# A change to a kernel

A Trainium2 kernel in Tile. Each change is traced through the code before it is run; then its result is given, and at the end why.

## The inputs

From the reference program:

~~~python
D_MODEL = 1024
BATCH = 1
SEQ = 1024
DEPTH = 1
DEC_BATCH = 1
DEC_SEQ = 32
PAST_LEN = 1024
CHUNK = 64
D_MIX = D_MODEL
D_CONV = D_MIX // 2
CONV_WIDTH = 31
CONV_BUF = CONV_WIDTH - 1
D_HGRN = D_MIX - D_CONV
HGRN_HEADS = 4
HGRN_DK = D_HGRN // HGRN_HEADS
HGRN_DV = D_HGRN // HGRN_HEADS
D_IN = 2 * D_CONV + 4 * D_HGRN
SPLITS = (D_CONV, 2 * D_CONV, 2 * D_CONV + D_HGRN, 2 * D_CONV + 2 * D_HGRN, 2 * D_CONV + 3 * D_HGRN)
N_MEM = 256
MEM_HEADS = 4
MEM_HEAD_DIM = D_MODEL // MEM_HEADS
D_FF = 2816
EPS = 1e-6
kernel_name = 'hymba_conformer_hgrn2_streaming_step'
_first_inputs = setup_inputs
~~~

The reference program's inputs, by name, type and shape:

~~~text
x_prompt: float32 [1, 1024, 1024]
x_sample: float32 [1, 32, 1024]
mem_prompt: float32 [1, 256, 1024]
state_conv: float32 [1, 1, 30, 512]
state_hgrn: float32 [1, 1, 4, 128, 128]
cache_mem_k: float32 [1, 1, 256, 4, 256]
cache_mem_v: float32 [1, 1, 256, 4, 256]
ffn1_norm: float32 [1, 1024]
ffn1_w_gate: float32 [1, 1024, 2816]
ffn1_w_up: float32 [1, 1024, 2816]
ffn1_w_down: float32 [1, 2816, 1024]
mix_norm: float32 [1, 1024]
w_in: float32 [1, 1024, 3072]
conv_dw: float32 [1, 31, 512]
conv_dw_b: float32 [1, 512]
conv_ln_g: float32 [1, 512]
conv_ln_b: float32 [1, 512]
hgrn_lb: float32 [2, 512]
hgrn_norm: float32 [1, 4, 128]
w_out: float32 [1, 1024, 1024]
mem_norm: float32 [1, 1024]
mem_wk: float32 [1, 1024, 1024]
mem_wv: float32 [1, 1024, 1024]
xattn_norm: float32 [1, 1024]
xattn_wq: float32 [1, 1024, 1024]
xattn_wo: float32 [1, 1024, 1024]
ffn2_norm: float32 [1, 1024]
ffn2_w_gate: float32 [1, 1024, 2816]
ffn2_w_up: float32 [1, 1024, 2816]
ffn2_w_down: float32 [1, 2816, 1024]
final_norm: float32 [1024]
~~~

## The kernel

This version passes the check below. Parts that the changes do not touch are left out, as marked.

~~~python
from contextlib import ExitStack
import concourse.bass as bass
import concourse.tile as tile
from concourse import mybir
from concourse.masks import make_identity
from concourse._compat import with_exitstack
F32 = mybir.dt.float32
F32R = mybir.dt.float32r
I32 = mybir.dt.int32
AF = mybir.ActivationFunctionType
ALU = mybir.AluOpType
AX = mybir.AxisListType
# ... lines 13 to 16 left out
KT = D // P
# ... lines 18 to 21 left out
NF = DFF // P
TH = 528
QB = TH // 2
KH = KT // 2
# ... lines 26 to 32 left out
NCT = DC // P
# ... lines 34 to 36 left out
BLK = ((0, 384), (384, 384), (768, 288))
# ... lines 38 to 45 left out
WARM = 12
BACK = 4
GATE = 1
AHEAD = 4
NJ = NF // 2
NM2 = KT // 2
# ... lines 52 to 57 stand in the diff
ORDERED = {mybir.EngineType.DVE, mybir.EngineType.PE}
@with_exitstack
def trunk(ctx: ExitStack, tc: tile.TileContext, a: dict, o: list):
    nc = tc.nc
    act, dve, pool, pe = nc.scalar, nc.vector, nc.gpsimd, nc.tensor
    (y_p, y_s, ncv_p, nhg_p, nmk, nmv, ncv_s, nhg_s) = o
    const = ctx.enter_context(tc.tile_pool(name="const", bufs=1))
    wpool = ctx.enter_context(tc.tile_pool(name="wpool", bufs=3))
    psum = {}
    dram = ctx.enter_context(tc.tile_pool(name="dram", bufs=1, space=DRAM))
# ... lines 68 to 92 left out
        for nm, n in part:
# ... lines 94 to 104 left out
    def other_vectors(sp):
# ... lines 106 to 121 left out
        dve.tensor_tensor(dd[:, 0, :], l0, mx, ALU.subtract)
        dve.tensor_tensor(dd[:, 1, :], l1, mx, ALU.subtract)
# ... lines 124 to 127 left out
        dve.tensor_scalar(noml, lb, 1.0, None, ALU.subtract)
# ... lines 129 to 134 left out
    def unit(src, d1):
        units.append((src, d1))
# ... lines 137 to 139 left out
    fast = set()
    def fetch():
        j = state["dma"]
        src, d1 = units[j]
# ... lines 144 to 153 left out
    def splits(n):
        return state["split"] < min(n, len(units)) and state["split"] not in fast
# ... lines 156 to 162 left out
    def w_now(i):
        while state["split"] <= i:
            split()
        return wsplit.pop(i)
    def split():
# ... lines 168 to 171 left out
        src, d1 = units[j]
        w = src.shape[1] * src.shape[2]
        hi = wpool.tile([P, 1024], F32R, tag="whi", name=f"whi{j}")[:, :w]
        lo = wpool.tile([P, 1024], F32R, tag="wlo", name=f"wlo{j}")[:, :w]
        act.activation(hi, t[:, :w], AF.Copy)
        dve.tensor_tensor(lo, t[:, :w], f32(hi), ALU.subtract)
        wsplit[j] = (hi.rearrange("p (a b) -> p a b", a=d1), lo.rearrange("p (a b) -> p a b", a=d1))
        state["split"] += 1
    def mm3(outs, lh, ll, rh, rl, start, stop):
        n = len(outs)
        for b in range(n):
            pe.matmul(outs[b], lh, rh[b], start=start, stop=False)
            pe.matmul(outs[b], lh, rl[b], start=False, stop=False)
        for b in range(n):
            pe.matmul(outs[b], ll, rh[b], start=False, stop=stop)
    side = []
    def bg(gen, rate=1.0, start=False):
        job = [gen, rate, 0.0]
        if start:
            next(gen)
        side.append(job)
        return job
    def tick():
        for job in list(side):
            job[2] += job[1]
            while job[2] >= 1.0:
                job[2] -= 1.0
                try:
                    next(job[0])
                except StopIteration:
                    side.remove(job)
                    break
    def drain(job):
        if job in side:
            for _ in job[0]:
                pass
            side.remove(job)
# ... lines 209 to 211 left out
    def chain_after(job, gen):
        while job in side:
            yield
        yield from gen
    def proj_steps(w, mcol, rhs, ks, name, by_block=False):
        hi, lo = w
        pt = [bank(f"{name}_{b}") for b in range(3)]
        outs = [pt[b][:, :BLK[b][1]] for b in range(3)]
        def steps():
            for bs in ((0,), (1,), (2,)) if by_block else ((0, 1, 2),):
                for i, (kw, kx) in enumerate(ks):
                    rr = [rhs(kx, b) for b in bs]
                    mm3([outs[b] for b in bs], hi[:, kw, mcol:mcol + P], lo[:, kw, mcol:mcol + P],
                        [x[0] for x in rr], [x[1] for x in rr], i == 0, i == len(ks) - 1)
                    yield
        return outs, steps()
# ... lines 228 to 242 left out
    def split_to(hi, lo, src, g=None):
        if g is None:
            act.activation(hi, src, AF.Copy)
            dve.tensor_tensor(lo, src, f32(hi), ALU.subtract)
        else:
            act.activation(hi, src, AF.Copy, scale=g)
            dve.scalar_tensor_tensor(lo, src, g, f32(hi), ALU.mult, ALU.subtract)
    def split_x(x, m, nm, sl=slice(0, T)):
# ... lines 251 to 266 left out
    def col_sums(src, width, pc, c0=0):
# ... lines 268 to 276 left out
    def diags(cs, c0, w):
        out, at_ = [], c0
        for c, o in cs:
# ... lines 280 to 284 left out
            out.append((dg[:, skip:skip + n], at_ - c0, n))
# ... lines 286 to 303 left out
    DORDER = ("a11", "s1", "s2", "s3", "a22", "s4", "a12")
    DSRC = {"a11": ((0, 0),), "s1": ((0, 1), (0, 0)), "s2": ((1, 1),), "s3": ((1, 1), (0, 1)), "a22": ((1, 0),),
            "s4": ((1, 1),), "a12": ((1, 0),)}
    def kp(w, c0, n):
        return w[0].rearrange("(k p) n -> p k n", p=P)[:, :, c0:c0 + n]
    def ffn_units(pre):
        up = []
# ... lines 311 to 317 stand in the diff
        for nm in DORDER:
            for u in range(NU):
                ids = []
                for r, c in DSRC[nm]:
                    parts, i, end = [], u * KT, min((u + 1) * KT, NJ * NM2)
                    while i < end:
                        mp, j = divmod(i, NJ)
                        n = min(end - i, NJ - j)
                        parts.append((i - u * KT, wd[r][:, j:j + n, (c * NM2 + mp) * P:(c * NM2 + mp + 1) * P]))
                        i += n
                    ids.append(unit(parts, end - u * KT))
                down[nm, u] = ids
                fast.update(ids)
        return up, down
    plan1 = ffn_units("ffn1")
    u_mem = {}
    for nm in ("mem_wk", "mem_wv"):
# ... lines 335 to 356 left out
    ORDER = ("a11", "s2", "s3", "a12", "s1", "a22", "s4")
    ORDER1 = ("a11", "a22", "a12", "s1", "s2", "s3", "s4")
    hd = dram.tile([len(DORDER), NJ, P, TH], F32, name="hd")
# ... lines 360 to 366 left out
    class Left:
        OWN = ("a11", "a12", "a22")
        LENT = {"s2": (0, 0), "s3": (KH, 0), "s1": (0, 1), "s4": (KH, 1)}
        def __init__(self, lp):
            self.lp, self.made, self.whole = lp, {}, set()
            self.slots = [(nm, k) for nm in ("a11", "s2", "s3", "s1", "a12", "s4")
                          for k in range(2 if nm == "a12" else KH)]
        def at(self, nm, k):
            if (nm, k) not in self.made:
                if nm in self.OWN:
                    t = own(self.lp, self.OWN.index(nm) * KH + k, [P, 2, TH], F32R, nm)
# ... lines 378 to 382 left out
        def put(self, nm, k, src):
# ... lines 384 to 386 left out
            dve.tensor_tensor(t[:, 1], src, f32(t[:, 0]), ALU.subtract)
            if k == KH - 1:
                self.whole.add(nm)
    class Blocks:
        def __init__(self, up, tp):
            self.gen, self.tp, self.made = self.make(up), tp, []
        def block(self, src):
            n = len(self.made)
            if n % 2 == 0:
                self.hi = wpool.tile([P, 1024], F32R, tag="whi", name="vhi")
                self.lo = wpool.tile([P, 1024], F32R, tag="wlo", name="vlo")
            sl = slice(n % 2 * 512, n % 2 * 512 + 512)
            hi, lo = self.hi[:, sl], self.lo[:, sl]
            act.activation(hi, src, AF.Copy)
            dve.tensor_tensor(lo, src, f32(hi), ALU.subtract)
            self.made.append((hi.rearrange("p (k n) -> p k n", k=KH), lo.rearrange("p (k n) -> p k n", k=KH)))
        def make(self, up):
            for i, (ja, jb) in enumerate(up):
                while state["dma"] < min(jb + 3, len(units)):
                    fetch()
                ra, rb = wraw.pop(ja), wraw.pop(jb)
                state["split"] = jb + 1
                b = {"a11": ra[:, :512], "a12": ra[:, 512:], "s4": rb[:, 512:]}
                b12, b22 = rb[:, :512], rb[:, 512:]
                def diff(nm, x, y):
                    b[nm] = self.tp.tile([P, 512], F32, tag="wt", name=f"b_{nm}", bufs=3)
                    dve.tensor_tensor(b[nm], x, y, ALU.subtract)
                for nm in ORDER if i else ORDER1:
                    if nm in ("s2", "a22") and "s1" not in b:
                        diff("s1", b12, b["a11"])
                        diff("s2", b22, b["s1"])
                    if nm == "a22":
                        diff("a22", b["s2"], b["a12"])
                    if nm == "s3":
                        diff("s3", b22, b12)
                    self.block(b[nm])
                    yield
        def ready(self, n):
# ... lines 425 to 435 stand in the diff
        def place(self, n):
            return self.left.at(*self.left.slots[n % (2 * NJ)])
        def split(self, n):
            while self.ns < min(n, self.n):
                self.load(self.ns + HRAW)
                t, s = self.raw.pop(self.ns), self.place(self.ns)
                self.ns += 1
                split_to(s[:, 0], s[:, 1], t)
            self.load(self.ns + HRAW)
    class DownBlocks:
        def __init__(self, down, lp):
            self.gen, self.lp, self.made = self.make(down), lp, []
        def make(self, down):
            keep = {}
            for nm in DORDER:
                for u in range(NU):
# ... lines 452 to 458 left out
                    if nm == "s1":
                        keep[u] = own(self.lp, 6 + u, [P, 2 * TH], F32, "keep")[:, :n * P]
                        dve.tensor_tensor(keep[u], raw[0], raw[1], ALU.subtract)
                        src = keep[u]
                    elif nm == "s2":
                        dve.tensor_tensor(keep[u], raw[0], keep[u], ALU.subtract)
                        src = keep[u]
                    elif nm == "s3":
                        dve.tensor_tensor(src, raw[0], raw[1], ALU.subtract)
                    elif nm == "a22":
                        dve.tensor_tensor(keep[u], keep[u], raw[0], ALU.subtract)
                        src = keep[u]
                    hi = wpool.tile([P, 1024], F32R, tag="whi", name="vhi")[:, :n * P]
                    lo = wpool.tile([P, 1024], F32R, tag="wlo", name="vlo")[:, :n * P]
                    act.activation(hi, src, AF.Copy)
                    dve.tensor_tensor(lo, src, f32(hi), ALU.subtract)
                    self.made.append((hi.rearrange("p (k n) -> p k n", k=n), lo.rearrange("p (k n) -> p k n", k=n)))
                    yield
        def ready(self, n):
            while len(self.made) < n and next(self.gen, 0) is None:
                pass
# ... lines 480 to 496 stand in the diff
                pe.matmul(outs[u], hi[:, k, :], A[:, 1, k, q], start=False, stop=False)
            for u in range(2):
# ... lines 499 to 510 stand in the diff
            for o, (tu, ru) in zip(outs, parts):
                if side:
# ... lines 513 to 524 stand in the diff
            def comb(nm, x, y, op, t=None):
                h[nm] = t if t is not None else self.tile(1)
                dve.tensor_tensor(h[nm], h[x], h[y], op)
                self.send(nm, j, h[nm])
            for b, nm in (((0, 0), "a11"), ((0, 1), "a12"), ((1, 1), "a22")):
                if key == b:
                    self.send(nm, j, h[key])
            if "s1" not in h and all(b in h for b in ((0, 0), (1, 0), (1, 1))):
                comb("s1", (1, 0), (1, 1), ALU.add)
                comb("s3", (0, 0), (1, 0), ALU.subtract, h[1, 0])
                comb("s2", "s1", (0, 0), ALU.subtract)
            if "s2" in h and (0, 1) in h:
                comb("s4", (0, 1), "s2", ALU.subtract)
                del self.h[j]
        def product(self, v, nm, pt, start=True):
            blocks = self.blocks
            blocks.ready(v + 1 + AHEAD)
            hi, lo = blocks.made[v]
            blocks.made[v] = None
            for k in range(KH):
                l = self.left.at(nm, k)
                kw = {"skip_group_check": True} if not start else {}
                for u in range(2):
                    o, q = pt[:, u, :QB], slice(u * QB, (u + 1) * QB)
                    pe.matmul(o, hi[:, k, :], l[:, 0, q], start=start and k == 0, stop=False, **kw)
                    pe.matmul(o, hi[:, k, :], l[:, 1, q], start=False, stop=False, **kw)
                for u in range(2):
                    o, q = pt[:, u, :QB], slice(u * QB, (u + 1) * QB)
                    pe.matmul(o, lo[:, k, :], l[:, 0, q], start=False, stop=k == KH - 1, **kw)
# ... lines 554 to 562 stand in the diff
                    if side == 0:
                        self.g[key] = t = t if t is not None else self.tile()
                        act.activation(t, src, AF.Silu)
                    else:
                        dve.tensor_tensor(self.g[key], self.g[key], src, ALU.mult)
# ... lines 568 to 573 stand in the diff
                        dve.tensor_tensor(c, t["u3"], B["s1"], ALU.add)
                        done((1, 1), c)
                    if "a22" in B and (1, 0) not in t and (1, 1) in t:
                        c = t[1, 0] = t["u3"]
                        dve.tensor_tensor(c, c, B["a22"], ALU.subtract)
                        done((1, 0), c)
                for nm in order:
# ... lines 581 to 594 stand in the diff
                        B[nm] = pt[:, :, :QB]
                        self.product(v, nm, pt)
                        if nm == "a11":
                            B1 = pt
                            t["p1"] = self.tile(side)
                            act.activation(t["p1"], B[nm], AF.Copy)
                        elif nm == "s2":
                            dve.tensor_tensor(t["p1"], t["p1"], B[nm], ALU.add)
                        elif nm == "s3":
                            t["u3"] = self.tile(side)
                            dve.tensor_tensor(t["u3"], t["p1"], B[nm], ALU.add)
                            rest()
                        elif nm == "a22" and order is ORDER1:
                            c = self.tile(side)
                            act.activation(c, B[nm], AF.Copy)
                            B[nm] = c
                        else:
                            B0 = pt if nm == "s1" else B0
# ... lines 613 to 618 stand in the diff
            xs = x[:, k, half(hf)]
            dve.scalar_tensor_tensor(xs, xs, gcol(gain, k), r_t[:, half(hf)], ALU.mult, ALU.mult)
        def puts(*todo):
            last = None
            for nm, k, src in todo:
                g = left.put(nm, k, src)
# ... lines 625 to 631 left out
        def add(dst, p_, q, op):
            dve.tensor_tensor(dst, p_, q, op)
# ... lines 634 to 636 left out
        yield from puts(*[("a11", k, x[:, k, h0]) for k in range(KH)])
        while "own" not in free:
            yield
        yield from puts(*[("a12", k, x[:, KH + k, h0]) for k in range(KH)])
        for k in range(KT):
            norm_x(k, 1)
            yield
        yield from puts(*[("a22", k, x[:, KH + k, h1]) for k in range(KH)])
# ... lines 645 to 650 stand in the diff
            yield
            add(x[:, KH + k, h0], x[:, KH + k, h0], x[:, k, h0], ALU.subtract)
            yield
        todo = [("s1", KH, h1, 1), ("s2", 0, h0, 0), ("s3", 0, h1, 0), ("s4", KH, h0, 1)]
        while todo:
            job = next((j for j in todo if j[3] in free), None)
# ... lines 657 to 663 stand in the diff
    def down_phase(hid, blocks, x, up_, last):
        U = [up_.tile([P, 2, QB], F32, name=f"u{mp}") for mp in range(NM2)]
        def load_x(m, hf):
            nc.sync.dma_start(out=x[:, m, half(hf)], in_=xd[m, :, half(hf)])
        def add(m, hf, p_, by=0.5):
            xs = pair(x[:, m, half(hf)])
            dve.scalar_tensor_tensor(xs, p_, by, xs, ALU.mult, ALU.add)
        def take(nm, mp, p_):
            u, m, n = U[mp], mp, mp + NM2
            if nm == "a11":
                act.activation(u, p_, AF.Copy)
                add(m, 0, p_)
            elif nm == "s1":
                add(n, 1, p_)
                add(n, 0, p_)
            elif nm == "s2":
                dve.tensor_tensor(u, u, p_, ALU.add)
                add(n, 0, u)
            elif nm == "s3":
                dve.tensor_tensor(u, u, p_, ALU.add)
                add(m, 1, u)
                add(n, 1, u)
                last(n, 1)
            elif nm == "a22":
                add(m, 1, p_, -0.5)
                last(m, 1)
            elif nm == "s4":
                add(n, 0, p_)
                last(n, 0)
            else:
                add(m, 0, p_)
                last(m, 0)
        loads = {"a11": lambda mp: ((mp, 0), (mp + NM2, 1)), "s1": lambda mp: ((mp + NM2, 0),),
                 "s2": lambda mp: ((mp, 1),)}
        for pi, nm in enumerate(DORDER):
            for mp in range(NM2):
                pt = two("pdn")
                for k in range(NJ):
                    i = mp * NJ + k
                    if i % KT == 0:
                        blocks.ready(pi * NU + i // KT + 3)
                        hi, lo = blocks.made[pi * NU + i // KT]
                    if pi == 0 and mp == 0:
                        hid.split(k + 1 + HLOOK)
                    hid.split((pi + 1) * NJ + (i + 1) // NM2)
                    l = hid.place(pi * NJ + k)
# ... lines 710 to 712 left out
                    wh, wl = hi[:, i % KT, :], lo[:, i % KT, :]
                    for u in range(2):
                        o, q = pt[:, u, :QB], slice(u * QB, (u + 1) * QB)
                        pe.matmul(o, wh, l[:, 0, q], start=k == 0, stop=False)
                        pe.matmul(o, wh, l[:, 1, q], start=False, stop=False)
                    for u in range(2):
                        o, q = pt[:, u, :QB], slice(u * QB, (u + 1) * QB)
                        pe.matmul(o, wl, l[:, 0, q], start=False, stop=k == NJ - 1)
                    tick()
                take(nm, mp, pt[:, :, :QB])
# ... lines 723 to 729 left out
    xs0 = ExitStack()
    x0p = xs0.enter_context(tc.tile_pool(name="x0p", bufs=1, side="right", reuse_waits="tile"))
    x = x0p.tile([P, KT, T], F32, name="x0")
    lps = ExitStack()
    lp = lps.enter_context(tc.tile_pool(name="left1", bufs=1))
    left = Left(lp)
    tps = ExitStack()
    tp = tps.enter_context(tc.tile_pool(name="t1", bufs=1, reuse_waits="tile"))
    up1, down1 = plan1
# ... lines 739 to 748 stand in the diff
            H["hid"].split(H["hid"].ns + 2)
# ... lines 750 to 755 stand in the diff
        ss = const.tile([P, NR], F32, name="ss")
        rv = const.tile([P, 2, NR], F32, name="rv")
        g1 = tp.tile([rows[0][1], P], F32, name="g1")
        rowt = [own(lp, j, [P, 2 * TH], F32, "row")[:RT, :D] for j in range(NR)]
        def load_rows(*tts):
            for tt in tts:
# ... lines 762 to 767 left out
        def square(tt):
            junk = tp.tile([P, 512], F32, tag="wt", name="junk", bufs=3)
# ... lines 770 to 778 left out
        def root_rows(hf):
            for u in range(2):
# ... lines 781 to 786 left out
                act.activation(r_t[:, hf * TH + u * QB:hf * TH + (u + 1) * QB], pr[:, :QB], AF.Copy)
        def turn(hf, k):
# ... lines 789 to 794 left out
            sls = [slice(hf * TH + u * QB, hf * TH + (u + 1) * QB) for u in range(2)]
            for u in range(2):
                act.activation(A[:, 0, k, sls[u]], px[u][:, :QB], AF.Copy, scale=g)
            dve.tensor_copy(x[:, k, sls[0]], px[0][:, :QB])
            act.activation(x[:, k, sls[1]], px[1][:, :QB], AF.Copy)
            for u in range(2):
                dve.scalar_tensor_tensor(A[:, 1, k, sls[u]], px[u][:, :QB], g, f32(A[:, 0, k, sls[u]]),
                                         ALU.mult, ALU.subtract)
            nc.sync.dma_start(out=xd[k, :, half(hf)], in_=x[:, k, half(hf)])
        pw = bank("warm")
        for _ in range(WARM):
            pe.transpose(pw[:, :P], ident, ident)
        vec_rows(g1, 0, rows[:1])
        load_rows(*range(HR))
        fetch()
        fetch()
# ... lines 811 to 817 stand in the diff
        turn(*seq[0])
        for s in range(2):
            U.weight(0, s)
        for i, (hf, k) in enumerate(seq):
            if i + 1 < len(seq):
                turn(*seq[i + 1])
            else:
                free.add("own")
# ... lines 826 to 829 left out
            if i == KT + 2:
                U.weight(1, 0)
            for s in range(2):
                U.step([G[s][:, u, :QB] for u in range(2)], 0, s, hf, k)
            if k < HR:
                square(hf * HR + k)
            if k == KT - 1:
                root_rows(hf)
                for s in range(2):
# ... lines 839 to 851 stand in the diff
    tps.close()
    hps.close()
    xs1 = ExitStack()
    x1p = xs1.enter_context(tc.tile_pool(name="x1p", bufs=1, side="right", reuse_waits="tile"))
    x = x1p.tile([P, KT, T], F32, name="x")
    memp = xs1.enter_context(tc.tile_pool(name="memp", bufs=1, side="right", reuse_waits="tile"))
    mT = []
    def mem_prep():
        mT.extend(own(lp, 6 + j, [P, 2, 2, NM], F32R, "mT") for j in range(4))
        for mt in range(2):
            t = own(lp, 10 + mt, [P, 2 * TH], F32, "mem")[:, :D]
            ms = memp.tile([P, 6], F32, tag="ms", name="ms", bufs=2)
            nc.sync.dma_start(out=t, in_=a["mem_prompt"][0, mt * P:(mt + 1) * P, :])
            yield
            for hf in range(2):
                act.activation(bank("pmq"), t[:, hf * 512:(hf + 1) * 512], AF.Square, accum_out=ms[:, hf:hf + 1])
            dve.tensor_tensor(ms[:, 2:3], ms[:, 0:1], ms[:, 1:2], ALU.add)
            dve.tensor_scalar(ms[:, 3:4], ms[:, 2:3], 1.0 / D, EPS, ALU.mult, ALU.add)
            rsqrt(ms[:, 4:5], ms[:, 3:4], ms[:, 5:6])
            dve.tensor_scalar(t, t, ms[:, 4:5], None, ALU.mult)
            yield
            for hf in range(2):
                pt = bank("pmt")
                for kk in range(4):
                    pe.transpose(pt[:, kk * P:(kk + 1) * P], t[:, (hf * 4 + kk) * P:(hf * 4 + kk + 1) * P], ident)
                for kk in range(4):
                    k = hf * 4 + kk
                    split_to(mT[k // 2][:, 0, k % 2, mt * P:(mt + 1) * P], mT[k // 2][:, 1, k % 2, mt * P:(mt + 1) * P],
                             pt[:, kk * P:(kk + 1) * P], gcol("mem_norm", k))
                yield
    sums = [0, 0]
    def last1(m, hf):
        sum_sq(memp, x, m, sl=half(hf), w=TH, first=not sums[hf])
# ... lines 885 to 891 stand in the diff
    drain(jm[0])
    fps.close()
    kvd = dram.tile([2, 2, P, D], F32, name="kvd")
    def normed():
        for _ in range(2):
            yield
# ... lines 898 to 905 left out
    with tc.tile_pool(name="kvst", bufs=1, reuse_waits="tile") as kp_:
        jn = bg(normed())
        for ni, (nm, dst) in enumerate((("mem_wk", nmk), ("mem_wv", nmv))):
            for c in range(2):
# ... lines 910 to 920 left out
                for mt in range(2):
                    kv = kp_.tile([P, 512], F32, tag="kv", name="kv", bufs=2)
                    act.activation(kv, pk[mt], AF.Copy)
                    nc.sync.dma_start(out=dst[0, 0].rearrange("m h d -> m (h d)")[mt * P:(mt + 1) * P, c * 512:(c + 1) * 512],
                                   in_=kv)
                    nc.sync.dma_start(out=kvd[ni, mt, :, c * 512:(c + 1) * 512], in_=kv)
        drain(jn)
# ... lines 928 to 934 left out
    with tc.tile_pool(name="heads", bufs=1, reuse_waits="tile") as hp, tc.manual_schedule(engines=ORDERED):
# ... lines 936 to 957 left out
        def taps():
            left = {ct: 0 for ct in range(NCT)}
            turn_ = 0
            while left:
                ready = [ct for ct in left if glu_done[ct]][:2]
                if not ready:
# ... lines 964 to 966 left out
                ct = ready[turn_ % len(ready)]
                k = left[ct]
# ... lines 969 to 974 left out
                left[ct] += 1
                if left[ct] == CW:
                    del left[ct]
# ... lines 978 to 983 left out
        def layer_norm():
            YB = YX // 3
            plan, cur = {}, {}
            def sums(b, sl):
                s1, s2 = tmp("l1", 2)[:, :YB], tmp("l2", 2)[:, :YB]
                cur[b] = (s1, s2)
                dve.tensor_tensor(s1, ycv[:, 0, sl], ycv[:, 1, sl], ALU.add)
                dve.tensor_tensor(s2, ycv[:, 2, sl], ycv[:, 3, sl], ALU.add)
                dve.tensor_tensor(s1, s1, s2, ALU.add)
# ... lines 993 to 995 left out
            def centre(b, sl, cts):
                s1, s2 = cur[b]
                for ct in cts:
                    dve.scalar_tensor_tensor(ycv[:, ct, sl], cur["pm"], -1.0 / DC, ycv[:, ct, sl], ALU.mult, ALU.add)
                    act.activation(s2 if ct else s1, ycv[:, ct, sl], AF.Square)
            def squares(b):
                s1, s2 = cur[b]
                dve.tensor_tensor(s1, s1, s2, ALU.add)
# ... lines 1004 to 1016 left out
            for b in range(3):
# ... lines 1018 to 1024 left out
                ):
                    plan.setdefault(LN_STEP * b + dt_, []).append(f)
                end = 2 * LN_STEP + 9
                plan.setdefault(end + b, []).append(lambda b=b: diag(b))
                plan.setdefault(end + 2 + b, []).append(lambda b=b: rows_(b))
                plan.setdefault(end + 3 + b, []).append(lambda b=b, sl=sl: scale(b, sl))
            plan.setdefault(end - 1, []).append(root)
# ... lines 1032 to 1049 left out
        jtaps = bg(chain(taps(), layer_norm(), swish()), RATE_CONV)
# ... lines 1051 to 1069 left out
        def new_conv():
            for nm, c0, dst in (("p", CB + NP - CB, ncv_p), ("s", UX - CB, ncv_s)):
# ... lines 1072 to 1076 left out
                nc.sync.dma_start(out=dst[0, 0], in_=nb)
                yield
        drain(bg(new_conv()))
# ... lines 1080 to 1127 left out
        def stage_a(h):
# ... lines 1129 to 1142 left out
            for b in range(3):
                pairs = PAIRS[b]
                nfull = sum(1 for _, n in pairs if n == P)
                for nm, src in (("tv", st["i"][b]), ("tk", st["kd"][b])):
# ... lines 1147 to 1153 left out
                    st[nm].append(t)
                yield
        def stage_b(h):
# ... lines 1157 to 1160 left out
            def later(t, f):
                todo.setdefault(t, []).append(f)
            def chain_step(b, j, o0, n, chs, cur):
# ... lines 1164 to 1171 left out
                for ci, (q0, qn) in enumerate(chs):
                    states.append(cur["S"])
# ... lines 1174 to 1177 left out
                    if cur["W"] is None:
# ... lines 1179 to 1185 left out
            def outs(b, j, o0, n, chs, cur):
# ... lines 1187 to 1212 left out
                dve.scalar_tensor_tensor(uy[:, h, c0:c0 + w], cur["py", b][:, :w], gcol("hgrn_norm", h), st["g"][b],
                                         ALU.mult, ALU.mult)
# ... lines 1215 to 1217 left out
            for b in range(3):
                for j, (o0, n) in enumerate(PAIRS[b]):
                    chs = [(0, NS)] if n < P else [(0, 64), (64, 64)]
                    later(p + LAG, lambda b=b, j=j, o0=o0, n=n, chs=chs: outs(b, j, o0, n, chs, cur))
# ... lines 1222 to 1231 left out
        for h in range(NH):
            st = ST[h] = {}
            if h:
                jb = bg(stage_b(h - 1))
            pt = proj(w_of(u_head[h]["f"]), 0, a_rhs, ALLK, "phf")
            jf = bg(evac_f(h, pt, st), start=True)
            pt = proj(w_of(u_head[h]["q"]), 0, a_rhs, ALLK, "phq")
            drain(jf)
            jq = bg(evac("q", pt, st), start=True)
            pt = proj(w_of(u_head[h]["i"]), 0, a_rhs, ALLK, "phi")
            drain(jq)
            if jb is not None:
                drain(jb)
            drain(bg(evac("i", pt, st)))
            ja = bg(stage_a(h))
            if h < NH - 1:
                pt = proj(w_of(u_head[h]["g"]), 0, a_rhs, ALLK, "phg")
                drain(ja)
                drain(bg(evac("g", pt, st)))
        drain(jtaps)
        ja[1] = 2.0
        jy = bg(fill_a())
        jb = bg(chain_after(ja, stage_b(NH - 1)), RATE_LAST)
        pt = proj(w_of(u_head[NH - 1]["g"]), 0, a_rhs, ALLK, "phg")
        drain(ja)
        drain(jy)
        drain(bg(evac("g", pt, st)))
# ... lines 1259 to 1262 left out
        drain(jb)
        drain(bg(last_out()))
        finish(po0)
    xs2 = ExitStack()
    x2p = xs2.enter_context(tc.tile_pool(name="x2p", bufs=1, side="right", reuse_waits="tile"))
# ... lines 1268 to 1270 left out
    with tc.tile_pool(name="outp", bufs=1, reuse_waits="tile") as op:
# ... lines 1272 to 1281 left out
        for m in range(KT):
            ja = bg(refill()) if m == KT - 1 else None
            pt = proj(w_of(u_out[m]), 0, a_rhs, ALLK, "pwo") if m else po0[0]
            drain(ja)
# ... lines 1286 to 1290 left out
        jr = bg(sums())
        pq0 = proj(w_of(u_q[0][0]), 0, a_rhs, ALLK, "pq")
        drain(jr)
    mixo.close()
    with tc.tile_pool(name="attn", bufs=1, reuse_waits="tile") as ap:
# ... lines 1296 to 1316 left out
        def prep_kv(h, nm, kr, vr):
# ... lines 1318 to 1325 left out
            dve.tensor_tensor(kT[:, 1], pk3, f32(kT[:, 0]), ALU.subtract)
# ... lines 1327 to 1331 left out
        def scores(h):
# ... lines 1333 to 1339 left out
            for tt in range(9):
# ... lines 1341 to 1352 left out
                dve.tensor_reduce(mx[:, 0:1], pscore, AX.X, ALU.max)
# ... lines 1354 to 1359 left out
        def mix_values(h):
            vT, vs, pr = KV[h]["p"][1], KV[h]["s"][1], PR[h]
            of = OF[h] = ap.tile([P, 2, 2, T], F32R, tag="q" if h == NH - 1 else "of", name="of", bufs=1)
            for b in range(3):
# ... lines 1364 to 1366 left out
                for mt in range(2):
# ... lines 1368 to 1371 left out
                    dve.tensor_tensor(pT[:, 1, mt, :np_], pt[:, :np_], f32(pT[:, 0, mt, :np_]), ALU.subtract)
# ... lines 1373 to 1379 left out
                for dt_ in range(2):
# ... lines 1381 to 1392 left out
                    dve.tensor_tensor(of[:, 1, dt_, cols(b)], po[:, :w], f32(of[:, 0, dt_, cols(b)]), ALU.subtract)
                yield
        def do_wo(h, last=None):
# ... lines 1396 to 1398 left out
            for j in range(2):
                w = w_of(u_wo[h][j])
                for jm in range(4):
                    m = j * 4 + jm
                    pt = proj(w, jm * P, o_rhs, [(0, 0), (1, 1)], "pwa")
                    for b in range(3):
                        dve.tensor_tensor(x[:, m, cols(b)], pt[b], x[:, m, cols(b)], ALU.add)
                    if last is not None:
                        last(m)
        do_q(0)
        for h in range(NH):
            js = bg(chain(scores(h), mix_values(h)), RS0 if h == 0 else RS)
# ... lines 1411 to 1414 left out
            drain(js)
        def last_wo(m):
            nc.sync.dma_start(out=xd[m], in_=x[:, m, :])
            split_x(x, m, "ffn2_norm")
            if m == KH:
                G[0] = [bank("cg")[:, :QB] for _ in range(2)]
            while m >= KH and len(ahead) < m:
                U.step(G[0], 0, 0, 0, len(ahead))
                ahead.append(m)
# ... lines 1424 to 1428 left out
        up2, down2 = plan2
        U = Up(up2, None)
        G, ahead = {}, []
        of = OF[NH - 1]
        for j in range(2):
            wh, wl = w_of(u_wo[NH - 1][j])
            for jm in range(4):
                m = j * 4 + jm
                ws = slice(jm * P, (jm + 1) * P)
                for hf in range(2):
                    pt = two("pwa")
                    for k in range(2):
                        qs = [slice(hf * TH + u * QB, hf * TH + (u + 1) * QB) for u in range(2)]
                        for u in range(2):
                            pe.matmul(pt[:, u, :QB], wh[:, k, ws], of[:, 0, k, qs[u]], start=k == 0, stop=False)
                            pe.matmul(pt[:, u, :QB], wh[:, k, ws], of[:, 1, k, qs[u]], start=False, stop=False)
                        for u in range(2):
                            pe.matmul(pt[:, u, :QB], wl[:, k, ws], of[:, 0, k, qs[u]], start=False, stop=k == 1)
                    xs = pair(x[:, m, half(hf)])
                    dve.tensor_tensor(xs, pt[:, :, :QB], xs, ALU.add)
                last_wo(m)
    lps = ExitStack()
    lp = lps.enter_context(tc.tile_pool(name="left2", bufs=1, reuse_waits="tile"))
    left = Left(lp)
    tps = ExitStack()
    tp = U.tp = tps.enter_context(tc.tile_pool(name="t2", bufs=1, reuse_waits="tile"))
# ... lines 1455 to 1461 stand in the diff
                sq = [tp.tile([P, 2, QB], F32, tag="t", name="sq", bufs=7) for _ in range(2)]
                for hf in range(2):
                    act.activation(sq[hf], pair(x[:, m, half(hf)]), AF.Square)
                    rs = pair(r_t[:, half(hf)])
                    dve.tensor_tensor(rs, rs, sq[hf], ALU.add)
                yield
            yield
            pc = pcr[:, 0, QB:]
# ... lines 1470 to 1473 left out
            for c0 in range(0, T, QB):
                u = c0 // QB % 2
                for dg, o, n in diags(cs, c0, QB):
                    pe.matmul(pcr[:, u, o:o + n], ones, dg, start=True, stop=True)
                act.activation(r_t[:, c0:c0 + QB], pcr[:, u, :QB], AF.Copy)
                yield
        while len(ahead) < KT:
            U.step(G[0], 0, 0, 0, len(ahead))
            ahead.append(KT)
        G[1], G[2] = two("cg"), two("cg")
        jr = bg(norm2(two("pcr")))
        for gi, (s, hf) in ((1, (1, 0)), (2, (0, 1))):
            for k in range(KT):
                U.step([G[gi][:, u, :QB] for u in range(2)], 0, s, hf, k)
        drain(jr)
        U.take(0, 0, 0, G[0])
        U.take(0, 1, 0, [G[1][:, :, :QB]])
        U.take(0, 0, 1, [G[2][:, :, :QB]])
# ... lines 1492 to 1503 stand in the diff
    x3p = xs1.enter_context(tc.tile_pool(name="x3p", bufs=1, side="right", reuse_waits="tile"))
    x = x3p.tile([P, KT, T], F32, name="x3")
    Y, sums = {}, [0, 0]
    def y_tile(tt):
        if tt not in Y:
            Y[tt] = own(lp, 6 + tt if tt < 5 else 11, [P, 2 * TH], F32, "y")[:, :D]
        return Y[tt]
    def last2(m, hf):
# ... lines 1512 to 1514 left out
        if hf == 1 and sums[1] == KT:
            bg(first_tokens(), 0.2)
        if hf == 0 and m % 2:
            end = sums[0] == KT
            job = bg(last_tokens(m - 1, end), 1.0)
            if end:
                drain(job)
# ... lines 1522 to 1573 left out
    with tc.manual_schedule(engines=START):
        down_phase(H["hid"], H["down"], x, x3p, last2)
# ... lines 1576 to 1586 left out
def kernel(**inputs):
# ... lines 1588 to 1591 left out
    arrays, args, outs = {}, {}, []
    for name in _INS:
        v = _np.ascontiguousarray(inputs[name])
        arrays[f"in_{name}"] = v
        args[name] = nc.dram_tensor(f"in_{name}", v.shape, mybir.dt.from_np(v.dtype), kind="ExternalInput").ap()
    for i, shape in enumerate(_OUTS):
        outs.append(nc.dram_tensor(f"out_{i}", shape, F32, kind="ExternalOutput").ap())
    with tile.TileContext(nc) as tc:
        trunk(tc, args, outs)
    r = _run(nc, [arrays], core_ids=[0])
    return tuple(r.results[0][f"out_{i}"] for i in range(len(_OUTS)))
~~~

## The check

Each version is built for the chip and then run in the instruction-level simulator with its race detector on. The run must end, and the outputs must be finite and agree with the reference within bounds. A version can fail by a data race, a semaphore race, a deadlock, NaN or inf, wrong values, a read of memory that it has not written, or a refusal by the build. The simulator fills memory that was never written with NaN and refuses most reads of bytes that still belong to an earlier tile. Tile gives a tile its slot at its first write; tiles of one tag take their slots in the order in which the code first writes them, while other ready work may be reordered; a deadlock over slots is found when the kernel is built. The race detector takes semaphore waits and drains, with what follows from them, as order. Queue order serves between TensorE's matmuls and transposes, except in the row-tile case below; on another engine it does not order a compute instruction's write after an earlier compute instruction's read, whatever the distance. It also counts as data races, when nothing orders them, two engines on one PSUM bank and 32-partition quadrant, reads included; two matmuls from different row tiles of one tiling mode into one bank and quadrant; and two Pool instructions in which different Q7 cores both read or both write the same 16 partitions, the cores being counted from each operand's start partition. A wait on an engine's compute instruction covers its earlier compute instructions. Most reads of SBUF or PSUM bytes last written under another tensor's name are refused, padding included.

## Change 1, to the kernel above

~~~diff
--- before.py
+++ after.py
@@ -52,6 +52,7 @@
 NU = -(-NJ * NM2 // KT)
 HRAW = 4
 HLOOK = 3
+PLAIN = 3
 BEHIND = 2
 ROOT = 4
 START = {mybir.EngineType.DVE, mybir.EngineType.PE, mybir.EngineType.Activation}
@@ -311,7 +312,7 @@
         for f in range(0, NF, 2):
             for nm in ("_w_gate", "_w_up"):
                 up.append(tuple(unit(kp(a[pre + nm], (f + i) * P, P), KT) for i in range(2)))
-                if f:
+                if len(up) > PLAIN:
                     fast.update(up[-1])
         wd = a[pre + "_w_down"][0].rearrange("(j r p) n -> r p j n", r=2, p=P)
         down = {}
@@ -425,11 +426,14 @@
             while len(self.made) < n and next(self.gen, 0) is None:
                 pass
     class Hidden:
-        def __init__(self, left, rp):
+        def __init__(self, left, rp, flush):
             self.left, self.rp, self.raw, self.nl, self.ns = left, rp, {}, 0, 0
+            self.flush = flush
             self.n = len(DORDER) * NJ
         def load(self, n):
             while self.nl < min(n, self.n, self.ns + HRAW):
+                if self.nl % NJ == NJ - 1:
+                    self.flush()
                 t = self.raw[self.nl] = self.rp.tile([P, TH], F32, tag="hraw", name="hraw", bufs=HRAW)
                 nc.sync.dma_start(out=t, in_=hd[self.nl // NJ, self.nl % NJ])
                 self.nl += 1
@@ -480,17 +484,17 @@
     class Up:
         def __init__(self, up, tp):
             self.up, self.tp, self.late, self.g = up, tp, None, {}
-            self.w, self.h = {}, {}
+            self.w, self.h, self.pend = {}, {}, []
         def tile(self, side=0):
             if side and self.late:
                 return self.late.tile([P, 2, QB], F32, tag="t", name="t", bufs=12)
             return self.tp.tile([P, 2, QB], F32, tag="t", name="t", bufs=7)
-        def weight(self, side, i):
-            if (side, i) not in self.w:
-                self.w[side, i] = w_now(self.up[side][i])
-            return self.w[side, i]
-        def step(self, outs, side, i, hf, k):
-            hi, lo = self.weight(side, i)
+        def weight(self, p, i):
+            if (p, i) not in self.w:
+                self.w[p, i] = w_now(self.up[p][i])
+            return self.w[p, i]
+        def step(self, outs, p, i, hf, k):
+            hi, lo = self.weight(p, i)
             for u in range(2):
                 q = slice(hf * TH + u * QB, hf * TH + (u + 1) * QB)
                 pe.matmul(outs[u], hi[:, k, :], A[:, 0, k, q], start=k == 0, stop=False)
@@ -499,12 +503,13 @@
                 q = slice(hf * TH + u * QB, hf * TH + (u + 1) * QB)
                 pe.matmul(outs[u], lo[:, k, :], A[:, 0, k, q], start=False, stop=k == KT - 1)
             tick()
-        def plain(self, side, i, hf):
+        def plain(self, p, i, hf):
             X = two("cx")
             for k in range(KT):
-                self.step([X[:, u, :QB] for u in range(2)], side, i, hf, k)
-            self.take(side, i, hf, [X[:, :, :QB]])
-        def take(self, side, i, hf, outs):
+                self.step([X[:, u, :QB] for u in range(2)], p, i, hf, k)
+            self.take(p, i, hf, [X[:, :, :QB]])
+        def take(self, p, i, hf, outs):
+            side = p % 2
             r = pair(r_t[:, half(hf)])
             t = self.g[hf, i] if side else self.tile()
             parts = [(t, r)] if len(outs) == 1 else [(t[:, u], r[:, u]) for u in range(2)]
@@ -513,12 +518,17 @@
                     dve.tensor_tensor(tu, tu, ru, ALU.mult)
                 dve.tensor_tensor(tu, o, tu if side else ru, ALU.mult)
             if side:
-                self.whole(0, (hf, i))
+                self.whole(p // 2, (hf, i))
+                self.flush()
             else:
                 act.activation(t, t, AF.Silu)
                 self.g[hf, i] = t
         def send(self, nm, j, t):
-            nc.sync.dma_start(out=hd[DORDER.index(nm), j], in_=t.rearrange("p u q -> p (u q)"))
+            self.pend.append((hd[DORDER.index(nm), j], t.rearrange("p u q -> p (u q)")))
+        def flush(self):
+            for dst, src in self.pend:
+                nc.sync.dma_start(out=dst, in_=src)
+            self.pend.clear()
         def whole(self, j, key):
             g, h = self.g, self.h.setdefault(j, {})
             h[key] = g.pop(key)
@@ -554,9 +564,9 @@
                 tick()
         def fast(self, left, blocks, before, more, after):
             self.left, self.blocks = left, blocks
-            v, n = 0, 7 * len(self.up[2:])
-            for p in range(2, len(self.up)):
-                side, f, order = p % 2, p - p % 2, ORDER1 if p == 2 else ORDER
+            v, n = 0, 7 * len(self.up[PLAIN:])
+            for p in range(PLAIN, len(self.up)):
+                side, f, order = p % 2, p - p % 2, ORDER1 if p == PLAIN else ORDER
                 B, t = {}, {}
                 def done(key, t, pt=None):
                     src = pt if pt is not None else t
@@ -568,6 +578,13 @@
                         self.whole(f // 2, key)
                 def rest():
                     if "u3" not in t:
+                        return
+                    if order is ORDER1:
+                        c = B["a22"]
+                        dve.tensor_tensor(c, t["u3"], c, ALU.subtract)
+                        done((1, 0), c)
+                        dve.tensor_tensor(t["u3"], t["u3"], B["s1"], ALU.add)
+                        done((1, 1), t["u3"])
                         return
                     if "s1" in B and (1, 1) not in t:
                         c = t[1, 1] = self.tile(side)
@@ -581,14 +598,14 @@
                     while nm not in left.whole:
                         next(before[0], None)
                     if nm == "s4":
-                        drain(before)
+                        if p == PLAIN:
+                            drain(before)
+                            self.late = more()
                         self.product(v, nm, B0, False)
                         dve.tensor_tensor(t["p1"], t["p1"], B["s1"], ALU.add)
                         done((0, 1), t["p1"])
                     elif nm == "a12":
                         self.product(v, nm, B1, False)
-                        if p == 3:
-                            self.late = more()
                         done((0, 0), None, B["a11"])
                     else:
                         pt = two(f"p{nm}")
@@ -613,6 +630,7 @@
                             rest()
                     v += 1
                     after(n - v)
+                    self.flush()
     def build(left, x, gain, free, blocks):
         h0, h1 = half(0), half(1)
         def norm_x(k, hf):
@@ -645,6 +663,7 @@
         for k in range(KH):
             add(x[:, KH + k, h1], x[:, KH + k, h1], x[:, k, h1], ALU.add)
             yield
+        for k in range(KH):
             add(x[:, k, h1], x[:, k, h0], x[:, k, h1], ALU.subtract)
             yield
             add(x[:, k, h0], x[:, KH + k, h1], x[:, k, h0], ALU.subtract)
@@ -657,7 +676,6 @@
             if job is None:
                 yield
                 continue
-            blocks.ready(2)
             todo.remove(job)
             nm, k0, h, _ = job
             yield from puts(*[(nm, k, x[:, k0 + k, h]) for k in range(KH)])
@@ -739,10 +757,10 @@
     hps = ExitStack()
     hrs = ExitStack()
     H = {}
-    def late_pool(xs, j, left):
+    def late_pool(xs, j, left, U):
         xs.close()
         hr = hrs.enter_context(tc.tile_pool(name=f"hraw{j}", bufs=1, side="right", reuse_waits="tile"))
-        H["hid"] = Hidden(left, hr)
+        H["hid"] = Hidden(left, hr, U.flush)
         return hps.enter_context(tc.tile_pool(name=f"late{j}", bufs=1, side="right", reuse_waits="tile"))
     def down_ahead(n, down):
         if n <= 6:
@@ -750,6 +768,19 @@
         if n == 1:
             H["down"] = DownBlocks(down, lp)
             H["down"].ready(2)
+    def rest_plain():
+        U.weight(1, 1)
+        U.weight(2, 0)
+        for hf in range(2):
+            for s in range(2):
+                if hf == s == 1:
+                    U.weight(2, 1)
+                U.plain(1, s, hf)
+        blocks.ready(2)
+        for hf in range(2):
+            for s in range(2):
+                U.plain(2, s, hf)
+            free.add(hf)
     with tc.manual_schedule(engines=START):
         NR = T // RT
         HR = NR // 2
@@ -811,7 +842,7 @@
         load_rows(*range(HR, NR))
         vec_cols(g1, 0, rows[0][1])
         U = Up(up1, tp)
-        blocks = Blocks(up1[2:], tp)
+        blocks = Blocks(up1[PLAIN:], tp)
         free = set()
         jb = build(left, x, "ffn1_norm", free, blocks)
         seq = [(hf, k) for hf in range(2) for k in range(KT)]
@@ -839,13 +870,9 @@
                     U.take(0, s, hf, [G[s][:, :, :QB]])
                 if hf == 0:
                     job = bg(jb)
-        U.weight(1, 1)
-        for hf in range(2):
-            for s in range(2):
-                U.plain(1, s, hf)
-            free.add(hf)
+        rest_plain()
         def more():
-            t = late_pool(xs0, 1, left)
+            t = late_pool(xs0, 1, left, U)
             bg(other_vectors(t), 0.1)
             return t
         U.fast(left, blocks, job, more, lambda n: down_ahead(n, down1))
@@ -885,7 +912,7 @@
         sums[hf] += 1
         nc.sync.dma_start(out=xd[m, :, half(hf)], in_=x[:, m, half(hf)])
         if sums == [1, KT]:
-            jm.append(bg(mem_prep(), 0.1))
+            jm.append(bg(mem_prep(), 0.2))
     jm = []
     with tc.manual_schedule(engines=START):
         down_phase(H["hid"], H["down"], x, memp, last1)
@@ -1455,7 +1482,7 @@
     hps = ExitStack()
     hrs = ExitStack()
     with tc.manual_schedule(engines=START):
-        blocks = Blocks(up2[2:], tp)
+        blocks = Blocks(up2[PLAIN:], tp)
         free = {"own"}
         def norm2(pcr):
             for m in range(KT - BEHIND, KT):
@@ -1492,12 +1519,8 @@
         job = bg(build(left, x, "ffn2_norm", free, blocks))
         U.weight(1, 0)
         U.plain(0, 1, 1)
-        U.weight(1, 1)
-        for hf in range(2):
-            for s in range(2):
-                U.plain(1, s, hf)
-            free.add(hf)
-        U.fast(left, blocks, job, lambda: late_pool(xs2, 2, left), lambda n: down_ahead(n, down2))
+        rest_plain()
+        U.fast(left, blocks, job, lambda: late_pool(xs2, 2, left, U), lambda n: down_ahead(n, down2))
     tps.close()
     hps.close()
     xs1 = ExitStack()
~~~

### Trace

1. The diff in order.
 - `PLAIN = 3`; `fast.update` is gated by `len(up) > PLAIN`.
 - `Hidden` gains `flush`, called before the load of each product's last row.
 - `Up` gains `pend`; the `side` argument of `weight`/`step`/`plain`/`take` becomes a pair index `p`; `send` queues and `flush` issues the DMAs to `hd`.
 - `fast` starts at `p = 3`, now side 1, with ORDER1. `rest` gets an ORDER1 branch (tag `t`, PSUM `B["s1"]`). `drain` and `more()` move to s4 of `p == PLAIN`.
 - `build` splits one loop and loses `blocks.ready(2)`.
 - `late_pool` takes `U`; `rest_plain` runs pairs 1 and 2 plainly (tags `whi`, `wlo`, `t`, `wt`; `A`).
 - `mem_prep` runs at rate 0.2.

2. Indices. `NF` = 22, so `up` has 22 pairs: p = 0 gate j0, 1 up j0, 2 gate j1, 3 up j1, up to 21 up j10. The fourth append gives length 4 > 3, so exactly `up[3:]` are fast, matching `Blocks(up1[PLAIN:])`. `Blocks` uses ORDER1 for its index 0, and `fast` uses it for `p == PLAIN`; they agree. Units 0 to 5 go through `w_now`, leaving `state["split"]` at 6, and `make` then pops raws 6 and 7 and sets 8. `take(1,…)` calls `whole(0, …)`; `take(2,…)` stores four new `g`; `p = 3` has `f = 2`, so `whole(1, key)` pops those four. Every key exists.

3. Could `whi`/`wlo`, three slots, deadlock? Before `rest_plain`, (0,0), (0,1) and (1,0) hold them. `U.weight(1,1)` takes the slot of (0,0) and `U.weight(2,0)` that of (0,1); the last matmuls of both are earlier. `U.weight(2,1)` is called at hf = s = 1, after `plain(1,0,1)`, the last reader of (1,0). `blocks.ready(2)` follows `plain(1,1,1)`, the last reader of (1,1), and two blocks share one tile pair. Each wait is on earlier PE work. In the second FFN `U.plain(0,1,1)` precedes `rest_plain`, so the count is the same. Tag `wt`: the first two ORDER1 blocks make s1, s2 and a22 differences, three tiles for three slots. No cycle.

4. Tag `t` has seven slots in `tp`. Pair 1: four `g`, then `comb` makes s1, s2 and s4 (s3 is in place), which is seven. `take` flushes after `whole`, so pair 2's tiles wait only on DMAs already issued. Pair 3 with `late` still None: four `g`, `p1` at a11, `c` at a22, `u3` at s3, again seven. Then `rest` runs: does s1, an eighth, find a slot? `done((1, 0), c)` is the last reader of `c`, and it precedes `done((1, 1), t["u3"])`, where `comb("s1")` allocates; s1 takes that slot. `u3` was last read by the multiply just before, so s2 takes its slot. Neither depends on a send still pending. s4's tile comes after `self.late = more()`, so from the twelve-slot pool. Pair 4 then allocates after the flush that ends the s4 trip.

5. Arithmetic of the ORDER1 branch. The old formulas are (1,0) = u3 − a22 and (1,1) = u3 + s1. New: `dve.tensor_tensor(c, t["u3"], c, ALU.subtract)` gives u3 − a22; `u3` is changed only afterwards by adding `B["s1"]`. `c` is the SBUF copy made by `elif nm == "a22" and order is ORDER1`. Only one operand is in PSUM, legal as the Trainium skill states for VectorE. At s1 in ORDER1 `rest` returns because u3 is missing, and after s3 `return` skips the old clauses. s4 then accumulates on `B0` after s1 has been read, and `p1 + B["s1"]` remains the (0,1) formula. (0,0) uses `B["a11"]` after a12 accumulates on `B1`, p1 having been copied earlier.

6. Deferred sends: is a queued source rewritten before its flush? `whole` sends (0,0), (0,1), (1,1), s1, s3, s2 and s4. The one in-place write, s3 into `h[1, 0]`, hits a tile that is not sent before it. `c`, `u3` and `p1` are multiplicands and are never sent. `del self.h[j]` drops a Python entry; `pend` keeps the access pattern, and the tile's last access becomes the flush DMA. No rewritten source is found.

7. Could a load of `hd` be traced before its store? `down_ahead` acts at n ≤ 6, inside p = 21, with ORDER a11, s2, s3, a12, s1, a22, s4. Calls at n = 6, 5, 4 and 3 bring `ns` to 2, 4, 6 and 8, with loads below 6, 8, 10 and 12. Row 10 (a11, j = 10) is loaded at n = 3, after a12, whose `done((0, 0), …)` queued it. `after` stands before `self.flush()`, but `if self.nl % NJ == NJ - 1` is met at 10, so `self.flush()` issues the store first. Rows 11 to 17 are j ≤ 6 of s1, stored trips ago. Row 21 comes in `down_phase`, after the final flush. Later last rows 32, 43 and so on follow likewise. The completion wait between DMAs that the Trainium skill demands is generated by Tile from that program order.

8. `build` and A. `free.add(hf)` follows both `plain(2, s, hf)`, the last readers of that half of `A`; s1 to s4 are written into lent parts only with the flag set. The split loop touches only column k and KH + k per trip: `x[KH+k, h1]` is final before `x[k, h0]` reads it, and trips with different k share nothing. Removing `blocks.ready(2)` there loses no data wait; `product` calls `blocks.ready(v + 1 + AHEAD)`.

9. `more()` closes the x pool. At p = 3's s4 the loop first advances `before` until s4 is whole, then `drain(before)` completes `build`, then the pool closes. Later pairs need no drain. H exists before n ≤ 6. `rest_plain` and `more` read `U`, `blocks` and `free` as names of `trunk` at call time, so each FFN uses its own.

10. `mem_prep` at 0.2 begins at `sums == [1, KT]`, the first s4 take. Its slots 6 to 11 held `keep`, last used for a22 blocks, already traced. About 77 ticks remain, giving 15 steps, enough for its eight or so. `two` and `bank` are left out, but the allocations are the same, only closer together.

11. The forecast is a pass. The riskiest new access is the load of row 10 against its queued store, closed by the flush inside `load`; next is the eighth `t` tile of pair 3, closed by the last read of `c`. What remains uncertain is the omitted raw-weight and PSUM allocation code.

Verdict before the run: it passes the check (chance of passing: 84 in 100).

### Result

The version passed the check. It also gave the right result on a Trainium2 chip.

## Why change 1 passed

A near version produced NaN or inf:

~~~text
NonfiniteError: hd_81 has 67584 nan elements, 100%
~~~

From that version to this one:

~~~diff
--- before.py
+++ after.py
@@ -427,9 +427,12 @@
                 pass
     class Hidden:
-        def __init__(self, left, rp):
+        def __init__(self, left, rp, flush):
             self.left, self.rp, self.raw, self.nl, self.ns = left, rp, {}, 0, 0
+            self.flush = flush
             self.n = len(DORDER) * NJ
         def load(self, n):
             while self.nl < min(n, self.n, self.ns + HRAW):
+                if self.nl % NJ == NJ - 1:
+                    self.flush()
                 t = self.raw[self.nl] = self.rp.tile([P, TH], F32, tag="hraw", name="hraw", bufs=HRAW)
                 nc.sync.dma_start(out=t, in_=hd[self.nl // NJ, self.nl % NJ])
@@ -755,8 +758,8 @@
     hrs = ExitStack()
     H = {}
-    def late_pool(xs, j, left):
+    def late_pool(xs, j, left, U):
         xs.close()
         hr = hrs.enter_context(tc.tile_pool(name=f"hraw{j}", bufs=1, side="right", reuse_waits="tile"))
-        H["hid"] = Hidden(left, hr)
+        H["hid"] = Hidden(left, hr, U.flush)
         return hps.enter_context(tc.tile_pool(name=f"late{j}", bufs=1, side="right", reuse_waits="tile"))
     def down_ahead(n, down):
@@ -870,5 +873,5 @@
         rest_plain()
         def more():
-            t = late_pool(xs0, 1, left)
+            t = late_pool(xs0, 1, left, U)
             bg(other_vectors(t), 0.1)
             return t
@@ -1518,5 +1521,5 @@
         U.plain(0, 1, 1)
         rest_plain()
-        U.fast(left, blocks, job, lambda: late_pool(xs2, 2, left), lambda n: down_ahead(n, down2))
+        U.fast(left, blocks, job, lambda: late_pool(xs2, 2, left, U), lambda n: down_ahead(n, down2))
     tps.close()
     hps.close()
~~~

The change breaks most easily where `send` no longer stores at once. It appends to `pend`, and `flush` issues the DMA later. In `fast` the call `after(n - v)` stands before `self.flush()`, so a load can be traced ahead of a queued store.

In the last pair, `p` = 21, the order is a11, s2, s3, a12. The calls with n = 6, 5, 4 and 3 load rows below 6, 8, 10 and 12. At n = 3 row 10 is read: a11 of j = 10. Its source was queued in that same a12 trip by `done((0, 0), None, B["a11"])`.

In the passing version `load` tests `if self.nl % NJ == NJ - 1:`. 10 % 11 = 10, so `self.flush()` issues the store before the load, and Tile orders the load behind it.

The near version differs only by that test and by passing `U.flush` down to it. Its message says that `hd_81` has 67584 NaN elements. That is 128 × 528, exactly one [P, TH] row, and all of it, which fits a load of a row not yet stored. The message does not name the row; row 10 is the likely one. The rule that unwritten memory holds NaN comes from the check's text; the order comes from the code.

The trace in hindsight. The forecast was right. Step 7 decided it: it found that `after` precedes `self.flush()`, counted the loads to row 10, and named the flush inside `load`. The near run bears this out. One clause of step 6 is too wide: that `c`, `u3` and `p1` are never sent holds for up pairs, where `done` only multiplies by them. In a gate pair `done` keeps such a tile as `self.g[key]`, and `whole` sends it in the next pair, after its last rewrite, so the step's conclusion stands. The recount holds: 22 pairs, seven `t` slots in pair 3, 77 ticks left at `sums == [1, KT]`. The pass settles the doubt left in steps 10 and 11 about the unseen `two`, `bank` and raw-weight lines as far as the check goes, and the chip run gave the right result as well.

To carry over. When stores to a DRAM scratch are queued and issued later, find every load of that scratch traced between the queueing and the flush, and check with real row numbers that a flush comes before the load of the newest row.
